# A change to a kernel

A Trainium2 kernel in raw Bass. Each change is traced through the code before it is run; then its result is given, and at the end why.

## The inputs

From the reference program:

~~~python
D_MODEL = 1024
BATCH = 1
SEQ = 1024
DEPTH = 2
DEC_BATCH = 8
DEC_SEQ = 1
PAST_LEN = 4096
PAGE_SIZE = 128
H_A = 8
DH_A = 64
W_A = H_A * DH_A
FORGET_BIAS = 2.0
H_B = 8
KV_B = 2
DH_B = 64
G_B = H_B // KV_B
W_B = H_B * DH_B
H_I = 8
D_I = 64
TOPK_MAX = 256
D_C = 512
CONV_W = 31
P_DIM = 256
N_BRANCH = 3
Q_BLOCK = 128
ROPE_THETA = 500000.0
ROT_DIM = DH_B // 4
DN_ALPHA = (2 * DEPTH) ** 0.25
DN_BETA = (8 * DEPTH) ** -0.25
LN_EPS = 1e-5
SPLIT_SIZES = (W_A, W_A, W_A, H_A, W_A,
               W_B, KV_B * DH_B, KV_B * DH_B, H_I * D_I, D_I, H_I, W_B,
               2 * D_C, D_C,
               N_BRANCH * D_MODEL)
D_IN = sum(SPLIT_SIZES)
kernel_name = "fox_dsa_conformer_gated_hybrid_step"
_drawn_inputs = setup_inputs
def setup_inputs(seed: int = 0) -> dict:
    key = jax.random.key(seed)
    ks = jax.random.split(key, 26)
    f32 = jnp.float32
    n_pages = PAST_LEN // PAGE_SIZE
    n_used = DEC_BATCH * n_pages
    n_phys = n_used + max(1, n_used // 4)
    def nrm(k, shape, scale):
        return scale * jax.random.normal(k, shape, f32)
    page_table = jax.random.permutation(ks[0], n_phys)[:n_used].reshape(DEC_BATCH, n_pages).astype(jnp.int32)
    return {
        'x_prompt': nrm(ks[1], (BATCH, SEQ, D_MODEL), 1.0),
        'x_sample': nrm(ks[2], (DEC_BATCH, DEC_SEQ, D_MODEL), 1.0),
        'cache_fox_kv': nrm(ks[3], (DEPTH, n_phys, PAGE_SIZE, 2, H_A, DH_A), 1.0),
        'cache_fox_logf': jax.nn.log_sigmoid(FORGET_BIAS + nrm(ks[4], (DEPTH, n_phys, PAGE_SIZE, H_A), 1.0)),
        'cache_dsa_kv': nrm(ks[5], (DEPTH, n_phys, PAGE_SIZE, 2, KV_B, DH_B), 1.0),
        'cache_dsa_idx_k': nrm(ks[6], (DEPTH, n_phys, PAGE_SIZE, D_I), 1.0),
        'state_conv': nrm(ks[7], (DEPTH, DEC_BATCH, CONV_W - 1, D_C), 0.5),
        'page_table': page_table,
        'p_prompt': nrm(ks[8], (DEPTH, BATCH, SEQ, P_DIM), 1.0),
        'p_sample': nrm(ks[9], (DEPTH, DEC_BATCH, DEC_SEQ, P_DIM), 1.0),
        'w_in': nrm(ks[10], (DEPTH, D_MODEL, D_IN), D_MODEL ** -0.5),
        'b_f': FORGET_BIAS + nrm(ks[11], (DEPTH, H_A), 0.1),
        'w_a': nrm(ks[12], (DEPTH, W_A, D_MODEL), DN_BETA * W_A ** -0.5),
        'w_b': nrm(ks[13], (DEPTH, W_B, D_MODEL), DN_BETA * W_B ** -0.5),
        'w_c': nrm(ks[14], (DEPTH, D_C, D_MODEL), DN_BETA * D_C ** -0.5),
        'w_out': nrm(ks[15], (DEPTH, D_MODEL, D_MODEL), DN_BETA * D_MODEL ** -0.5),
        'ln_g': 1.0 + nrm(ks[16], (DEPTH, D_MODEL), 0.02),
        'ln_b': nrm(ks[17], (DEPTH, D_MODEL), 0.02),
        'conv_w': nrm(ks[18], (DEPTH, CONV_W, D_C), CONV_W ** -0.5),
        'conv_b': nrm(ks[19], (DEPTH, D_C), 0.02),
        'conv_ln_g': 1.0 + nrm(ks[20], (DEPTH, D_C), 0.02),
        'conv_ln_b': nrm(ks[21], (DEPTH, D_C), 0.02),
        'w_pe': nrm(ks[22], (DEPTH, P_DIM, D_MODEL), P_DIM ** -0.5),
        'w_pe_gate': nrm(ks[23], (DEPTH, D_MODEL, D_MODEL), D_MODEL ** -0.5),
    }
def setup_inputs(seed=0):
    import zlib
    import numpy as np
    out = dict(_drawn_inputs(seed))
    spreads = {}
    factors = {'cache_fox_logf': 8.0,
     'cache_dsa_kv': 7.073,
     'cache_dsa_idx_k': 7.577,
     'w_b': 4.43,
     'conv_b': 8.0,
     'conv_ln_g': 8.0,
     'conv_ln_b': 8.0}
    for name, (base, spread) in spreads.items():
        noise = np.random.default_rng([zlib.crc32(name.encode()), seed]).standard_normal(out[name].shape)
        drawn = base * np.exp(spread * noise) if base else spread * noise
        out[name] = __import__('jax').numpy.asarray(drawn.astype(out[name].dtype))
    for name, factor in factors.items():
        out[name] = (out[name] * factor).astype(out[name].dtype)
    return out
~~~

## The kernel

This version passes the check below. Parts that the changes do not touch are left out, as marked.

~~~python
from contextlib import ExitStack, contextmanager
import concourse.bass as bass
from concourse import mybir
F32 = mybir.dt.float32
BF16 = mybir.dt.bfloat16
I32 = mybir.dt.int32
ALU = mybir.AluOpType
ACT = mybir.ActivationFunctionType
AX = mybir.AxisListType.X
RED = bass.bass_isa.ReduceOp
P = 128
D, SEQ, DEPTH, DB, PAGE = 1024, 1024, 2, 8, 128
NPG = 4096 // PAGE
NG = NPG + 1
H, DH, KV = 8, 64, 2
W = H * DH
TOPK = 256
CW = 31
PD = 256
NT = SEQ // P
TOK = SEQ + DB
KT = D // P
# ... lines 23 to 27 left out
QB, KB, VB, QI, KI, WI, GB = 2056, 2568, 2696, 2824, 3336, 3400, 3408
# ... lines 29 to 32 left out
def rows(t):
    return P if t < NT else DB
def cols(t):
    return slice(t * P, t * P + rows(t))
class Tick:
    def __init__(self, sem):
        self.sem, self.n = sem, 0
    def on(self, ins):
        self.n += 1
        return ins.then_inc(self.sem, 1)
class Weave:
    def __init__(self, bg=None):
        self.bg = bg or {"slots": 0}
        self.next = {}
    def at(self, name, eng, done, of):
        self.upto(name, eng, self.bg["slots"] * done // of)
    def upto(self, name, eng, k):
        k = min(k + self.bg.get("lead", {}).get(name, 0), self.bg["slots"])
        if name in self.bg:
            for n in range(self.next.get(name, 0), k):
                self.bg[name](eng, n)
# ... lines 54 to 59 stand in the diff
        sems = {}
        stage_sems = ExitStack()
        gathered = [ctx.enter_context(nc.semaphore(f"gathered{h}")) for h in range(2)]
        def S(name):
            if name not in sems:
                sems[name] = stage_sems.enter_context(nc.semaphore(name))
            return sems[name]
        @contextmanager
        def stage():
# ... lines 69 to 81 left out
            stage_sems.close()
            sems.clear()
        def sb(c, name, shape, dt=F32):
            return c.enter_context(nc.sbuf_tensor(name, shape, dt))
        PS = ctx.enter_context(nc.psum_tensor("PS", [P, 8, 512], F32))
        small = sb(ctx, "small", [P, C_SEL - C_CAUS])
        ident = sb(ctx, "ident", [P, P])
# ... lines 89 to 97 left out
        with stage() as c0:
            block = c0.enter_context(nc.Block())
            @block.sync
            def _(sp):
                sp.dma_start(y_p[0], io["x_prompt"][0]).then_inc(S("init_x"), 16)
                sp.dma_start(y_s[:, 0], io["x_sample"][:, 0]).then_inc(S("init_x"), 16)
                sp.dma_start(small[:, :], io["consts"][:, C_CAUS:C_SEL]).then_inc(S("init_c"), 16)
                sp.dma_start(ident[:, :], io["consts"][:, C_ID:C_ID + P]).then_inc(S("init_c"), 16)
                sp.dma_start(ptab[:, :], io["page_table"].rearrange("(o b) n -> o (b n)", o=1)).then_inc(S("init_c"), 16)
                sp.wait_ge(S("init_x"), 32)
                sp.wait_ge(S("init_c"), 48)
            @block.vector
            def _(dv):
                dv.wait_ge(S("init_c"), 48)
                dv.tensor_scalar(ptab[:, :], ptab[:, :], 0, io["cache_fox_kv"].shape[1] - 1, ALU.max, ALU.min) \
                    .then_inc(S("init_v"), 1)
                dv.memset(first_row[:, :], 0.0).then_inc(S("init_v"), 1)
                dv.tensor_copy(idb[:, :], ident[:, :]).then_inc(S("init_v"), 1)
                dv.tensor_copy(causb[:, :], caus).then_inc(S("init_v"), 1)
        def bank(b, w=512, r=P):
            return PS[0:r, b, 0:w]
        def turn_x(l, xT):
            with stage() as c:
# ... lines 121 to 123 left out
                def _(sp):
                    for t in range(NT + 1):
                        if t >= 3:
                            sp.wait_ge(S("x_turned"), t - 2)
                        src = y_p[0, cols(t), :] if t < NT else y_s[:, 0, :]
                        sp.dma_start(xt[t % 3][0:rows(t), :], src).then_inc(S(f"x_load{t % 3}"), 16)
# ... lines 130 to 144 left out
                def _(dv):
                    for t in range(NT + 1):
                        dv.wait_ge(S("x_turned"), t + 1)
                        dv.tensor_copy(xT[:, 0:4, cols(t)], src(t, 0)).then_inc(S("x_out_v"), 1)
                @block.scalar
                def _(act):
                    for t in range(NT + 1):
                        act.wait_ge(S("x_turned"), t + 1)
                        act.copy(xT[:, 4:8, cols(t)], src(t, 1)).then_inc(S("x_out_a"), 1)
        def project(name, l, xT, chunks, bg=None):
# ... lines 155 to 177 left out
            for j, (c, t) in enumerate(jobs):
                q = slot_of[j] % 3 if j in slot_of else 3
                stored_before[j] = (q, store_n[q])
                store_n[q] += 16 * len(chunks[c]["store"](t)) if "store" in chunks[c] else 0
            with stage() as c_:
                wb = [sb(c_, f"{name}_w{i}", [P, KT, 512]) for i in range(min(2, len(chunks)))]
                tmp = [sb(c_, f"{name}_t{i}", [P, 512]) for i in range(3)]
                rt = sb(c_, f"{name}_r", [P, 4, H, 8])
                W_ = Weave(bg(c_) if bg else None)
                block = c_.enter_context(nc.Block())
                pieces = [sum(1 for _ in ch["cols"]) for ch in chunks]
                def tile_of(j):
                    c, t = jobs[j]
                    ch = chunks[c]
# ... lines 192 to 196 left out
                def _(sp):
                    def load(c):
                        if c >= 2:
                            sp.wait_ge(S(f"{name}_mm"), (c - 1) * (NT + 1))
                        at = 0
# ... lines 202 to 231 left out
                def _(pe):
                    def turn(j):
# ... lines 234 to 249 left out
                        ins.then_inc(S(f"{name}_turned"), 1)
                    for j, (c, t) in enumerate(jobs):
# ... lines 252 to 262 left out
                        ins.then_inc(S(f"{name}_mm"), 1)
# ... lines 264 to 269 left out
                def _(act):
                    for j, (c, t) in enumerate(jobs):
                        ch = chunks[c]
                        w = sum(w for _, w in ch["cols"])
                        act.wait_ge(S(f"{name}_mm"), j + 1)
                        if j in slot_of and slot_of[j] >= 3:
                            jp = tmp_jobs[slot_of[j] - 3]
                            chp = chunks[jobs[jp][0]]
                            if has(jp, "turn"):
                                act.wait_ge(S(f"{name}_turned"), turned[jp] + 1)
# ... lines 280 to 287 left out
                def _(pool):
                    W_.end("pool", pool)
                @block.vector
                def _(dv):
# ... lines 292 to 301 left out
                    def tout(j):
# ... lines 303 to 307 left out
                        dv.wait_ge(S(f"{name}_turned"), k + 1)
# ... lines 309 to 312 left out
                    for j in range(J):
                        mid(j)
                        if j >= 1:
                            tout(j - 1)
# ... lines 317 to 322 stand in the diff
                v = tile[:, first:first + heads * DH].rearrange("p (h d) -> p h d", d=DH)
                x1, x2 = v[:, :, 0:8], v[:, :, 8:16]
# ... lines 325 to 335 left out
            return mid
        def times(Y):
# ... lines 338 to 344 stand in the diff
            with stage() as c:
                Pb = [sb(c, f"{name}_P{i}", [P, SEQ]) for i in range(2)]
                PTb = [sb(c, f"{name}_PT{i}", [P, 512]) for i in range(4)]
                mn = sb(c, f"{name}_mn", [P, 4])
# ... lines 349 to 355 stand in the diff
                def sc(j, w):
                    return PS[:, 2 * (j % 2):2 * (j % 2) + 2, :].rearrange("p a n -> p (a n)")[:, 0:w]
                def copy_turned(eng, j, parity):
                    for G in range(g0[j], g0[j + 1]):
# ... lines 360 to 365 left out
                        copy = eng.tensor_copy if parity else eng.copy
                        copy(PTb[G % 4][:, 0:n], PS[:, 4 + parity, 0:n]).then_inc(S(f"{name}_pt{parity}"), 1)
                @block.sync
# ... lines 369 to 374 stand in the diff
                        W_.at("sp", sp, j + 1, J)
                    W_.end("sp", sp)
                @block.gpsimd
                def _(pool):
                    W_.end("pool", pool)
# ... lines 380 to 576 left out
                def _(act):
                    parts = [(P, slice(0, NT)), (DB, slice(NT, NT + 1))]
                    act.wait_ge(S("lf_nabs"), 2)
                    for r, s in parts:
                        act.activation(nx[0:r, s, :], nx[0:r, s, :], ACT.Exp).then_inc(S("lf_exp"), 1)
                    act.wait_ge(S("lf_exp"), 2)
                    for r, s in parts:
                        act.activation(nx[0:r, s, :], nx[0:r, s, :], ACT.Ln, bias=1.0).then_inc(S("lf_ln"), 1)
        def pages(eng, n, k):
            _, vals = nc.values_load_multi_w_load_instructions(
# ... lines 587 to 589 left out
        def fox_bias(l, SFX):
            L0 = DB * NPG // 8
            def bg(c):
# ... lines 593 to 595 left out
                ones = sb(c, "dones", [P, P])
                tick = Tick(S("fb_tick"))
                def sp(eng, k):
                    if k == 0:
                        eng.dma_start(tri[:, :], io["consts"][:, C_LOW:C_LOW + P]).then_inc(S("fb_c"), 16)
                        eng.dma_start(ones[:, :], io["consts"][:, C_TRI + P:C_TRI + 2 * P]).then_inc(S("fb_c"), 16)
                def act(eng, k):
                    if k < L0:
                        b, g = k * 8 // NPG, k * 8 % NPG
                        for i, v in enumerate(pages(eng, k * 8, 8)):
                            eng.dma_start(LF[:, b, g + i, :], io["cache_fox_logf"][l, v]).then_inc(S("fb_lf"), 16)
                def pe(eng, k):
                    i = k - L0 - 2
                    if 0 <= i < 4:
                        if i == 0:
                            eng.wait_ge(S("fb_c"), 32)
                            eng.wait_ge(S("fb_lf"), 16 * DB * NPG)
# ... lines 613 to 616 left out
                        eng.matmul(PS[:, 7, :], ones[:, :], lf, start=True, stop=True).then_inc(S("fb_mm"), 1)
                def link(eng, ins):
                    tick.on(ins)
                    eng.wait_ge(tick.sem, tick.n)
# ... lines 621 to 640 left out
        def fox_decode(l, SFX, yT, bs, tag):
# ... lines 642 to 652 left out
            def bg(c):
# ... lines 654 to 662 left out
                ones = sb(c, f"fones{tag}", [P, P])
# ... lines 664 to 671 left out
                def sp(eng, k):
                    if k == 0:
                        eng.dma_start(ones[:, :], io["consts"][:, C_TRI + P:C_TRI + 2 * P]).then_inc(S("fd_c"), 16)
# ... lines 675 to 681 left out
                    if k < n * NGR:
# ... lines 683 to 688 left out
                        if g == 8:
                            if i >= 1:
                                eng.wait_ge(S("fd_s"), i)
                            eng.dma_start(kn[0:1, :], z[l, bs[i]:bs[i] + 1, KA:KA + W]).then_inc(S("fd_kn"), 16)
                    for G in range(n * NVG):
# ... lines 694 to 701 left out
                        if g == 4:
                            if i >= 1:
                                eng.wait_ge(S("fd_av"), i)
                            eng.dma_start(vn[0:1, :], z[l, bs[i]:bs[i] + 1, VA:VA + W]).then_inc(S("fd_vn"), 16)
# ... lines 706 to 712 left out
                def act(eng, k):
# ... lines 714 to 720 left out
                    if k % NGR == 7 and 2 <= k // NGR <= n + 1:
# ... lines 722 to 726 left out
                        for p in range(VG):
                            eng.copy(Us[32 * p:32 * p + H, :], PS[32 * p:32 * p + H, 7, :]).then_inc(S("fd_u"), 1)
                def pe(eng, k):
                    if k % NGR == 8 and 2 <= k // NGR <= n + 1:
                        turned(eng, k // NGR - 2)
                    for i in range(max(k // NGR - 2, 0), min(k // NGR, n)):
                        values(eng, i, k - (i + 1) * NGR)
# ... lines 734 to 762 left out
                def link(eng, ins):
                    tick.on(ins)
                    eng.wait_ge(tick.sem, tick.n)
# ... lines 766 to 823 left out
        OFF = [P * b * (b + 1) // 2 for b in range(NT + 1)]
        def index_prompt(qT, kiT, wi, pen, bg):
            jobs = [(b, h) for b in range(2, NT) for h in range(H)]
            NB = NT - 2
            with stage() as c:
# ... lines 829 to 837 left out
                W_ = Weave(bg(c))
# ... lines 839 to 842 left out
                def _(sp):
                    W_.end("sp", sp)
                @block.gpsimd
                def _(pool):
                    W_.end("pool", pool)
# ... lines 848 to 885 left out
                    def link(ins):
                        tick.on(ins)
                        dv.wait_ge(tick.sem, tick.n)
# ... lines 889 to 944 left out
        def index_decode(l, rank):
# ... lines 946 to 952 left out
            def bg(c):
# ... lines 954 to 956 left out
                qT = sb(c, "qiTd", [P, DB, H])
# ... lines 958 to 962 left out
                ones = sb(c, "iones", [P, P])
# ... lines 964 to 970 left out
                def sp(eng, k):
                    if k == 0:
                        eng.dma_start(tri[:, :], io["consts"][:, C_TRI:C_TRI + P]).then_inc(S("id_c"), 16)
                        eng.dma_start(ones[:, :], io["consts"][:, C_TRI + P:C_TRI + 2 * P]).then_inc(S("id_c"), 16)
# ... lines 975 to 993 left out
                def pe(eng, k):
# ... lines 995 to 1025 left out
                    if B0 <= k < E0:
                        eng.wait_ge(S("id_c1"), k - B0 + 1)
                        eng.matmul(PS[:, 7, 0:DB], ones[:, :], c1[:, :], start=True, stop=True).then_inc(S("id_cnt"), 1)
                    if k == E0:
# ... lines 1030 to 1033 left out
                        eng.matmul(PS[:, 7, 0:DB], ones[:, :], c1[:, :], start=True, stop=True).then_inc(S("id_pre"), 1)
                        eng.wait_ge(S("id_kept"), 1)
                        eng.matmul(PS[:, 5, 0:NQ], tri[:, :], ef, start=True, stop=True)
                        eng.matmul(PS[:, 6, 0:NQ], ones[:, :], ef, start=True, stop=True).then_inc(S("id_pre"), 1)
                def act(eng, k):
                    G = k - 3
                    if 0 <= G < len(groups):
                        eng.wait_ge(S("id_turn"), G + 1)
                        if G >= 1:
                            eng.wait_ge(S("id_mm"), G)
                        eng.copy(kpT[:, :], PS[:, 4, :]).then_inc(S("id_tout"), 1)
# ... lines 1045 to 1050 left out
                def link(eng, ins):
                    tick.on(ins)
                    eng.wait_ge(tick.sem, tick.n)
# ... lines 1054 to 1132 left out
        RW = 16
        PER = io["cache_dsa_kv"].shape[1] * PAGE
        MARK = 128
        def dsa_list(l, rank):
            def bg(c):
                tri = sb(c, "ltri", [P, RW])
# ... lines 1139 to 1145 stand in the diff
                ra, rb = [sb(c, f"l{x}", [P, DB, NG]) for x in ("ra", "rb")]
                ri = sb(c, "lri", [P, DB, NG], I32)
                ha = [sb(c, f"lha{i}", [P, NG, RW], BF16) for i in range(2)]
                hb = sb(c, "lhb", [P, NG, RW])
                mv = [sb(c, f"lmv{i}", [P, 3, NG, RW], BF16) for i in range(2)]
# ... lines 1151 to 1154 left out
                def sp(eng, k):
                    if k == 0:
                        eng.dma_start(own[:, :], io["consts"][:, C_TRI:C_TRI + P]).then_inc(S("dl_c"), 16)
                        eng.dma_start(ones[:, :], io["consts"][:, C_TRI + P:C_TRI + 2 * P]).then_inc(S("dl_c"), 16)
# ... lines 1159 to 1161 left out
                    if k == START + DB + 1:
                        eng.wait_ge(S("dl_row"), 2)
                        with nc.allow_non_contiguous_dma("sixteen numbers at a time"):
                            for col, src in ((C_ROW, row), (C_NEW, new)):
                                eng.dma_start(z[l, :, col:col + TOPK].rearrange("b (a r) -> a b r", a=RW), src[:, :, :]) \
                                    .then_inc(S("dl_st"), 16)
                        eng.wait_ge(S("dl_st"), 32)
# ... lines 1169 to 1181 stand in the diff
                    tick.on(ins)
                    eng.wait_ge(tick.sem, tick.n)
                def dv(dv, k):
                    if k == 5:
# ... lines 1186 to 1204 stand in the diff
                        link(dv, dv.scalar_tensor_tensor(out=ra[:, :, :], in0=rank[:, :, :], scalar=-1.0, in1=rb[:, :, :],
                                                         op0=ALU.add, op1=ALU.subtract))
                    i = k - START
                    if 0 <= i < DB:
# ... lines 1209 to 1219 left out
                        dv.tensor_tensor(mv[i % 2][:, 2], hb[:, :, :],
                                         vals[:, i, :, 2].unsqueeze(2).to_broadcast([P, NG, RW]), ALU.mult) \
                            .then_inc(S("dl_hot"), 1)
# ... lines 1223 to 1229 stand in the diff
                                                         op0=ALU.mult, op1=ALU.add))
                        link(dv, dv.tensor_tensor(row[:, :, :], got[:, 0], row[:, :, :], ALU.add))
                        dv.tensor_scalar(row[:, :, :], row[:, :, :], float(DEPTH * PER - 1), None, ALU.min) \
# ... lines 1233 to 1236 left out
        def dsa_decode(l, oa):
            LATE = 12
            def bg(c):
# ... lines 1240 to 1246 left out
                kT = sb(c, "dkT", [P, DB, 256])
# ... lines 1248 to 1322 left out
                def act(eng, k):
# ... lines 1324 to 1328 left out
                    if i == 5:
                        for r in range(2):
                            eng.wait_ge(S("dd_nm"), 1)
                            eng.activation(Pd[:, r, :], PS[:, 7, 256 * r:256 * r + 256], ACT.Exp, bias=nm[:, r:r + 1],
                                           scale=DH ** -0.5, accum_out=rs[:, r:r + 1]).then_inc(S("dd_exp"), 1)
                def link(eng, ins):
                    tick.on(ins)
                    eng.wait_ge(tick.sem, tick.n)
                def dv(dv, k):
# ... lines 1338 to 1348 left out
                    if i == 4:
                        dv.wait_ge(S("dd_mm"), 4)
                        link(dv, dv.tensor_reduce(m1[:, :], PS[:, 7, :].rearrange("p (r n) -> p r n", r=2), AX, ALU.max))
                        dv.tensor_scalar(nm[:, :], m1[:, :], -DH ** -0.5, None, ALU.mult).then_inc(S("dd_nm"), 1)
# ... lines 1353 to 1366 left out
        def gate_decode(G8, yTd, oa, ya, yb):
            with stage() as c:
# ... lines 1369 to 1372 left out
                def _(sp):
                    sp.wait_ge(S("gd_ot"), 1)
                    for n in range(KV):
                        for b in range(DB):
                            q = 32 * n + 4 * b
                            sp.dma_start(ybs[b, 4 * n:4 * n + 4, :], ot[q:q + 4, 64 * n:64 * n + 64]) \
                                .then_inc(S("gd_st"), 16)
                    sp.wait_ge(S("gd_st"), 16 * KV * DB)
                    sp.dma_start(Yb[:, :], ybs[:, :, :].rearrange("b h d -> b (h d)")).then_inc(S("gd_Y"), 16)
                @block.vector
                def _(dv):
# ... lines 1384 to 1386 left out
                    dv.tensor_tensor(Yb[:, :], Yb[:, :], G8[1][:, :], ALU.mult).then_inc(S("gd_b"), 1)
                    dv.wait_ge(S("gd_t"), 2)
                    src = [PS[:, i, :].rearrange("p (k q) -> p k q", k=4)[:, :, 0:DB] for i in range(2)]
                    dv.tensor_tensor(ya[:, :, cols(NT)], src[0], yTd[:, :, :], ALU.mult).then_inc(S("gd_y"), 1)
                    dv.tensor_copy(yb[:, :, cols(NT)], src[1]).then_inc(S("gd_y"), 1)
# ... lines 1392 to 1402 left out
        def conv_weights(l, uT, cwT, cb):
            def bg(c):
                cw = sb(c, "cw", [CW, W])
                def sp(eng, k):
                    if k == 0:
                        eng.dma_start(cw[:, :], io["conv_w"][l]).then_inc(S("cw_load"), 16)
                        with nc.allow_non_contiguous_dma("512 biases"):
                            eng.dma_start(cb[:, :], io["conv_b"][l, :].rearrange("(f p) -> p f", p=P)) \
                                .then_inc(S("cw_b"), 16)
                        eng.wait_ge(S("cw_b"), 16)
                def pe(eng, k):
                    if k == 4:
                        eng.wait_ge(S("cw_load"), 16)
                        for f in range(4):
                            ins = eng.transpose(PS[:, 6, f * P:f * P + CW], cw[:, f * P:(f + 1) * P], ident[0:CW, 0:CW])
                        ins.then_inc(S("cw_turned"), 1)
                def dv(eng, k):
                    if k == 0:
                        eng.memset(uT[:, :, 0:U0], 0.0).then_inc(S("cw_zero"), 1)
# ... lines 1422 to 1427 left out
        def conv_taps(uT, cwT, cb, cv, taps):
            def bg(c):
                tick = Tick(S("cv_tap"))
                def dv(eng, k):
# ... lines 1432 to 1437 left out
                    else:
                        tick.on(eng.scalar_tensor_tensor(out=cv[f][:, :], in0=uT[:, f, w:w + SEQ],
                                                         scalar=cwT[:, f, w:w + 1], in1=cv[f][:, :],
# ... lines 1441 to 1447 stand in the diff
                sv = [sb(c, f"sv{i}", [4 * U0, W]) for i in range(2)]
                gb = sb(c, "cgb", [P, 2, W])
# ... lines 1450 to 1456 stand in the diff
                        sp.dma_start(sv[i][:, :], io["state_conv"][l, 4 * i:4 * i + 4].rearrange("b w n -> (b w) n")) \
                            .then_inc(S("cv_c"), 16)
# ... lines 1459 to 1464 stand in the diff
                    pe.wait_ge(S("cv_c"), 32)
                    for i in range(2):
# ... lines 1467 to 1470 left out
                    for t in [NT] + list(range(NT)):
# ... lines 1472 to 1476 left out
                            pe.wait_ge(S("cv_read"), n - 1)
                        for f in range(4):
# ... lines 1479 to 1484 stand in the diff
                        r = DB if n == 0 else P
                        t = NT if n == 0 else n - 1
                        act.wait_ge(S("cv_mv"), n + 1)
# ... lines 1488 to 1499 stand in the diff
                            s = PS[:, 1 + i, f * P:f * P + 4 * U0].rearrange("p (b w) -> p b w", b=4)
                            link(dv.tensor_tensor(cdm[:, 4 * i:4 * i + 4, 0:U0], s,
                                                  cwT[:, f, 0:U0].unsqueeze(1).to_broadcast([P, 4, U0]), ALU.mult))
                        link(dv.tensor_scalar(cdm[:, :, U0], ud[:, f, :], cwT[:, f, U0:CW], None, ALU.mult))
# ... lines 1504 to 1507 left out
                    for n in range(NT + 1):
# ... lines 1509 to 1515 left out
                        dv.tensor_scalar(mv[0:r, 1:2], mv[0:r, 1:2], EPS, None, ALU.add).then_inc(S("cv_mv"), 1)
                        dv.wait_ge(S("cv_sd"), n + 1)
                        link(dv.reciprocal(sd[0:r, 1:2], sd[0:r, 0:1]))
                        dv.tensor_scalar(y, src, mv[0:r, 0:1], sd[0:r, 1:2], ALU.subtract, ALU.mult) \
                            .then_inc(S("cv_read"), 1)
# ... lines 1521 to 1526 stand in the diff
            JQ = len(jobs) // 6
            brw = [io["w_a"], io["w_b"], io["w_c"]]
            with stage() as c:
                wg = [sb(c, f"wg{i}", [P, KT, 512]) for i in range(2)]
# ... lines 1531 to 1575 left out
                def _(act):
                    for j in range(len(jobs)):
                        act.wait_ge(S("mg_g"), j + 1)
                        if j >= 2:
                            act.wait_ge(S("mg_acc"), j - 1)
                        act.activation(sg[j % 2], PS[:, 2 * (j % 4), 0:TC], ACT.Sigmoid).then_inc(S("mg_s"), 1)
# ... lines 1582 to 1596 left out
        def turn_h(h, dst):
            with stage() as c:
# ... lines 1599 to 1613 left out
                def _(dv):
                    for t in range(NT + 1):
                        dv.wait_ge(S("th_t"), t + 1)
                        dv.tensor_copy(dst[0][:, :, cols(t)], src(t, 0)).then_inc(S("th_v"), 1)
                @block.scalar
                def _(act):
                    for t in range(NT + 1):
                        act.wait_ge(S("th_t"), t + 1)
                        act.copy(dst[1][:, :, cols(t)], src(t, 1)).then_inc(S("th_a"), 1)
        def mix(l, mT, h, wo, wg, we, Y):
            with stage() as c:
                free = Y[:, 0:NT, :].rearrange("p t n -> p (t n)")
                xt = [free[:, i * D:(i + 1) * D] for i in range(2)]
                gb = free[:, 2 * D:4 * D].rearrange("p (a n) -> p a n", a=2)
                bs = sb(c, "lbs", [P, 2, 6])
                mv = sb(c, "lmv", [P, 2])
# ... lines 1630 to 1632 left out
                def _(sp):
                    sp.dma_start(gb[:, 0, :], io["ln_g"][l, :].partition_broadcast(P)).then_inc(S("mx_g"), 16)
                    sp.dma_start(gb[:, 1, :], io["ln_b"][l, :].partition_broadcast(P)).then_inc(S("mx_g"), 16)
                    for t in range(NT + 1):
# ... lines 1637 to 1639 left out
                        sp.dma_start(xt[t % 2][0:rows(t), :], src).then_inc(S(f"mx_x{t % 2}"), 16)
# ... lines 1641 to 1658 left out
                def _(act):
                    for t in range(NT + 1):
                        r = rows(t)
                        act.wait_ge(S("mx_mv"), t + 1)
                        act.activation(sd[0:r, 0:1], mv[0:r, 1:2], ACT.Sqrt).then_inc(S("mx_sd"), 1)
                @block.vector
                def _(dv):
                    tick = Tick(S("mx_tick"))
                    def link(ins):
                        tick.on(ins)
                        dv.wait_ge(tick.sem, tick.n)
                    dv.wait_ge(S("mx_g"), 32)
                    for t in range(NT + 1):
# ... lines 1672 to 1682 left out
                        dv.tensor_scalar(mv[0:r, 1:2], mv[0:r, 1:2], EPS, None, ALU.add).then_inc(S("mx_mv"), 1)
# ... lines 1684 to 1688 left out
        def embed(l, hT, h, wgs, we, Y):
            with stage() as c:
                pt = [sb(c, f"ep{i}", [P, PD]) for i in range(2)]
# ... lines 1692 to 1695 left out
                def store(sp, t):
                    sp.wait_ge(S("em_y"), t + 1)
                    dst = y_p[0, cols(t), :] if t < NT else y_s[:, 0, :]
                    sp.dma_start(dst, sg[t % 2][0:rows(t), :]).then_inc(S(f"em_st{t % 2}"), 16)
                @block.sync
                def _(sp):
                    sp.dma_start(wgs[1], io["w_pe_gate"][l, D // 2:D, :].rearrange("(k p) n -> p k n", p=P)) \
                        .then_inc(S("em_w"), 16)
                    for t in range(NT + 1):
# ... lines 1705 to 1707 left out
                        sp.dma_start(pt[t % 2][0:rows(t), :], src).then_inc(S(f"em_p{t % 2}"), 16)
# ... lines 1709 to 1776 left out
        def to(dst, scale=None):
            def out_(dv, src, t):
                d = dst[:, :, cols(t)]
                if scale is None:
                    return dv.tensor_copy(d, src)
                return dv.tensor_scalar(d, src, scale, None, ALU.mult)
# ... lines 1783 to 1785 left out
        def layer(l):
            with ExitStack() as L:
                xT = sb(L, "xT", [P, KT, TOK])
                turn_x(l, xT)
                with ExitStack() as c:
                    Y = sb(c, "Y", [P, NT + 1, W])
                    G8 = [sb(c, "G8a", [DB, W])]
                    yTd = sb(c, "yTd", [P, 4, DB])
                    rank = sb(c, "rank", [P, DB, NG])
                    oa = sb(c, "oa", [P, KV, DB, H // KV])
                    with ExitStack() as f:
                        SFX = f.enter_context(nc.sbuf_tensor("SFX", [P, DB, NG, H], F32, side="right"))
                        fox(l, xT, Y, SFX, yTd)
                        y = [sb(c, "ya", [P, 4, TOK])]
                        project("ga", l, xT, [gate(GA, Y, G8[0][:, :], y[0])],
                                bg=fox_decode(l, SFX, yTd, FOX_B[1], "b"))
                    with ExitStack() as v:
                        def right(name, shape, keep=v):
                            return keep.enter_context(nc.sbuf_tensor(name, shape, F32, side="right"))
                        ud, cwT, cb = right("ud", [P, 4, DB]), right("cwT", [P, 4, CW]), right("cb", [P, 4])
                        cv = [right(f"cv{i}", [P, SEQ]) for i in range(4)]
# ... lines 1807 to 1817 stand in the diff
                    mT = sb(c, "mT", [P, KT, TOK])
                    wo = sb(c, "wo", [P, KT, D])
                    merge(l, xT, y, mT, wo, Y)
                    wg, we = sb(c, "ewg", [P, KT // 2, D]), sb(c, "ewe", [P, 2, D])
# ... lines 1822 to 1826 left out
        FOX_B = [list(range(0, 6)), [6, 7]]
        TAPS = [range(0, 84), range(84, 4 * CW)]
        def gate(col, Y, g8, y):
            return dict(cols=[(col, W)], func=ACT.Silu, mid=times(Y), turn=full, out=to(y),
                        keep=lambda t: g8 if t == NT else None)
        def fox(l, xT, Y, SFX, yTd):
            with ExitStack() as c:
                qT = sb(c, "qT", [P, 4, TOK])
                kT = sb(c, "kT", [P, 4, TOK])
# ... lines 1836 to 1845 left out
                project("pf", l, xT, [
                    dict(cols=[(QA, W)], turn=full, out=to(qT, -DH ** -0.5), store=keep_z(l, QA, W)),
                    dict(cols=[(KA, W)], turn=full, out=to(kT), store=store(0, KA)),
                    dict(cols=[(VA, W)], keep=lambda t: V[0:rows(t), t, :], store=store(1, VA)),
                    dict(cols=[(FA, H)], keep=lambda t: fa[0:rows(t), t, :]),
                ], bg=fox_bias(l, SFX))
# ... lines 1852 to 1859 stand in the diff
                vb = sb(c, "vb", [P, NT + 1, P])
                pen = sb(c, "pen", [P, OFF[NT]])
                inner = ExitStack()
# ... lines 1863 to 1880 left out
                project("pi", l, xT, [
# ... lines 1882 to 1886 left out
                    dict(cols=[(VB, P)], keep=lambda t: vb[0:rows(t), t, :], store=store_vb),
                    dict(cols=[(WI, H)], keep=lambda t: wi[0:rows(t), t, :], store=keep_z(l, WI, H)),
                ], bg=taps(TAPS[0]))
                index_prompt(qT, kiT, wi, pen, index_decode(l, rank))
                inner.close()
# ... lines 1892 to 1900 stand in the diff
                    return [(out[11][l, :, U0 - 1, :], lambda v: v)]
                return [(out[10][l, 0], lambda v: v[P - U0:P, :])] if t == NT - 1 else []
            def u_out(dv, src, t):
                return dv.tensor_copy(ud[:, :, :] if t == NT else uT[:, :, U0 + t * P:U0 + (t + 1) * P], src)
            project("pu", l, xT, [
                dict(cols=[(GLU_G, W)], func=ACT.Sigmoid, keep=lambda t: Y[0:rows(t), t, :]),
                dict(cols=[(GLU_A, W)], mid=times(Y), turn=full, out=u_out, store=store_u)],
                bg=conv_weights(l, uT, cwT, cb))
# ... lines 1909 to 1944 left out
    arrays, io = {}, {}
# ... lines 1946 to 1948 left out
        io[name] = nc.dram_tensor(f"in_{name}_dram", a.shape, _mybir.dt.from_np(a.dtype), kind="ExternalInput").ap()
# ... lines 1950 to 1955 left out
~~~

## The check

Each version is built for the chip and then run in the instruction-level simulator with its race detector on. The run must end, and the outputs must be finite and agree with the reference within bounds. A version can fail by a data race, a semaphore race, a deadlock, NaN or inf, wrong values, a read of memory that it has not written, or a refusal by the build. The simulator fills memory that was never written with NaN and refuses most reads of bytes that still belong to an earlier tile.

## Change 1, to the kernel above

~~~diff
--- before.py
+++ after.py
@@ -54,6 +54,18 @@
         self.next[name] = max(k, self.next.get(name, 0))
     def end(self, name, eng):
         self.upto(name, eng, self.bg["slots"])
+class Weaves:
+    def __init__(self, bgs):
+        self.all = [Weave(b) for b in bgs]
+    def at(self, name, eng, done, of):
+        for w in self.all:
+            w.at(name, eng, done, of)
+    def first(self, name, eng):
+        for w in self.all:
+            w.upto(name, eng, 0)
+    def end(self, name, eng):
+        for w in self.all:
+            w.end(name, eng)
 def program(nc, io, out, z, ybs):
     ctx = ExitStack()
     with ctx:
@@ -317,6 +329,62 @@
                         W_.at("dv", dv, j + 1, J)
                     tout(J - 1)
                     W_.end("dv", dv)
+        def gate_tiles(name, l, xT, col, G, g8):
+            def bg(c):
+                w = sb(c, f"{name}_w", [P, KT, W])
+                def sp(eng, k):
+                    if k == 0:
+                        for q in range(4):
+                            eng.dma_start(w[:, 2 * q:2 * q + 2, :],
+                                          io["w_in"][l, 2 * q * P:(2 * q + 2) * P, col:col + W].rearrange("(k p) n -> p k n", p=P)) \
+                                .then_inc(S(f"{name}_w{q}"), 16)
+                def pe(eng, t):
+                    if t <= NT:
+                        if t >= 1:
+                            eng.wait_ge(S(f"{name}_raw"), t)
+                        for k in range(KT):
+                            if t == 0 and k % 2 == 0:
+                                eng.wait_ge(S(f"{name}_w{k // 2}"), 16)
+                            ins = eng.matmul(PS[0:rows(t), 7, :], xT[:, k, cols(t)], w[:, k, :],
+                                             start=(k == 0), stop=(k == KT - 1))
+                        ins.then_inc(S(f"{name}_mm"), 1)
+                def act(eng, k):
+                    t = k - 1
+                    if 0 <= t <= NT:
+                        eng.wait_ge(S(f"{name}_mm"), t + 1)
+                        eng.copy(G[:, t, :] if t < NT else g8, PS[0:rows(t), 7, :]).then_inc(S(f"{name}_raw"), 1)
+                return dict(slots=NT + 2, lead={"sp": 1, "pe": 1, "act": 1}, sp=sp, pe=pe, act=act)
+            return bg
+        def gate_turn(name, G, g8, Y, y):
+            with stage() as c:
+                block = c.enter_context(nc.Block())
+                @block.scalar
+                def _(act):
+                    for t in range(NT):
+                        act.activation(G[:, t, :], G[:, t, :], ACT.Silu).then_inc(S(f"{name}_silu"), 1)
+                    act.activation(g8, g8, ACT.Silu).then_inc(S(f"{name}_silu"), 1)
+                @block.tensor
+                def _(pe):
+                    for t in range(NT):
+                        pe.wait_ge(S(f"{name}_mul"), t + 1)
+                        if t >= 4:
+                            pe.wait_ge(S(f"{name}_out"), t - 3)
+                        for f in range(4):
+                            ins = pe.transpose(PS[:, t % 4, f * P:(f + 1) * P], G[:, t, f * P:(f + 1) * P], ident[:, :])
+                        ins.then_inc(S(f"{name}_turned"), 1)
+                @block.vector
+                def _(dv):
+                    def out_(t):
+                        dv.wait_ge(S(f"{name}_turned"), t + 1)
+                        dv.tensor_copy(y[:, :, cols(t)], PS[:, t % 4, :].rearrange("p (f q) -> p f q", f=4)) \
+                            .then_inc(S(f"{name}_out"), 1)
+                    for t in range(NT):
+                        dv.wait_ge(S(f"{name}_silu"), t + 1)
+                        dv.tensor_tensor(G[:, t, :], G[:, t, :], Y[:, t, :], ALU.mult).then_inc(S(f"{name}_mul"), 1)
+                        if t >= 2:
+                            out_(t - 2)
+                    out_(NT - 2)
+                    out_(NT - 1)
         def rope(heads, first=0, dup=None):
             def mid(dv, tick, tile, t, rt):
                 r = rows(t)
@@ -338,7 +406,7 @@
             def mid(dv, tick, tile, t, rt):
                 return dv.tensor_tensor(tile, tile, Y[0:rows(t), t, :], ALU.mult)
             return mid
-        def attend(name, qT, kT, v_of, Y, fill, add_of, causal, bg=None):
+        def attend(name, qT, kT, v_of, Y, fill, add_of, causal, bgs=()):
             jobs = [(h, b) for h in range(H) for b in range(NT)]
             grp = [(j, g) for j, (h, b) in enumerate(jobs) for g in range((b + 4) // 4)]
             g0 = [sum(1 for jj, _ in grp if jj < j) for j in range(len(jobs) + 1)]
@@ -349,7 +417,7 @@
                 rs = sb(c, f"{name}_rs", [P, 4])
                 ri = sb(c, f"{name}_ri", [P, 4])
                 nc_b = [sb(c, f"{name}_nc{i}", [P, SEQ]) for i in range(2)] if fill else None
-                W_ = Weave(bg(c) if bg else None)
+                W_ = Weaves([bg(c) for bg in bgs])
                 J = len(jobs)
                 extra = fill(c, Pb[0]) if fill else None
                 block = c.enter_context(nc.Block())
@@ -369,6 +437,7 @@
                 def _(sp):
                     if fill:
                         extra["load"](sp)
+                    W_.first("sp", sp)
                     for j in range(J):
                         if j >= 1:
                             sp.wait_ge(S(f"{name}_min"), j)
@@ -1139,7 +1208,7 @@
                 own = sb(c, "lown", [P, P])
                 ones = sb(c, "lones", [P, P])
                 pt = sb(c, "lpt", [P, DB, NPG], I32)
-                cut = sb(c, "lcut", [P, 2, DB, NPG], I32)
+                cut = sb(c, "lcut", [P, DB, NPG], I32)
                 part = sb(c, "lpart", [P, 1])
                 iota = sb(c, "liota", [P, 2, RW])
                 vals = sb(c, "lvals", [P, DB, NG, 3])
@@ -1169,13 +1238,13 @@
                 def pe(eng, k):
                     if k == 4:
                         eng.wait_ge(S("dl_c"), 48)
-                        eng.matmul(PS[:, 7, 480:480 + RW], ones[:, :], own[:, 0:RW], start=True, stop=True) \
+                        eng.matmul(PS[:, 6, 480:480 + RW], ones[:, :], own[:, 0:RW], start=True, stop=True) \
                             .then_inc(S("dl_iota"), 1)
                     i = k - START - 1
                     if 0 <= i < DB:
                         eng.wait_ge(S("dl_hot"), 2 * i + 2)
                         for g in range(NG):
-                            ins = eng.matmul(PS[0:RW, 7, 48 * i:48 * i + 48], ha[i % 2][:, g, :], mv[i % 2][:, :, g, :],
+                            ins = eng.matmul(PS[0:RW, 6, DH + 48 * i:DH + 48 * i + 48], ha[i % 2][:, g, :], mv[i % 2][:, :, g, :],
                                              start=(g == 0), stop=(g == NG - 1))
                         ins.then_inc(S("dl_mm"), 1)
                 def link(eng, ins):
@@ -1186,19 +1255,19 @@
                         dv.wait_ge(S("dl_c"), 48)
                         link(dv, dv.tensor_scalar(pt[:, :, :], pt[:, :, :], 0, io["cache_dsa_kv"].shape[1] - 1,
                                                   ALU.max, ALU.min))
-                        tick.on(dv.tensor_scalar(cut[:, 0], pt[:, :, :], 127, None, ALU.bitwise_and))
-                        tick.on(dv.tensor_scalar(cut[:, 1], pt[:, :, :], 7, None, ALU.arith_shift_right))
+                        link(dv, dv.tensor_scalar(cut[:, :, :], pt[:, :, :], 127, None, ALU.bitwise_and))
+                        tick.on(dv.tensor_scalar(pt[:, :, :], pt[:, :, :], 7, None, ALU.arith_shift_right))
                         link(dv, dv.tensor_reduce(part[:, :], own[:, :], AX, ALU.add))
                         link(dv, dv.tensor_scalar(part[:, :], part[:, :], -1.0, float(P), ALU.mult, ALU.add))
                         link(dv, dv.memset(vals[:, :, :, :], 0.0))
                         tick.on(dv.tensor_scalar(vals[:, :, 0:NPG, 0], vals[:, :, 0:NPG, 0], part[:, :], None, ALU.add))
-                        for e in range(2):
-                            tick.on(dv.tensor_copy(vals[:, :, 0:NPG, 1 + e], cut[:, e]))
+                        for e, digits in enumerate((cut, pt)):
+                            tick.on(dv.tensor_copy(vals[:, :, 0:NPG, 1 + e], digits[:, :, :]))
                         link(dv, dv.tensor_scalar(vals[:, :, NPG, 2], vals[:, :, NPG, 2], float(MARK), None, ALU.add))
                     if k == 6:
                         dv.wait_ge(S("dl_iota"), 1)
-                        tick.on(dv.tensor_scalar(iota[:, 0, :], PS[:, 7, 480:480 + RW], -1.0, None, ALU.add))
-                        link(dv, dv.tensor_scalar(iota[:, 1, :], PS[:, 7, 480:480 + RW], -1.0, float(RW), ALU.add, ALU.mult))
+                        tick.on(dv.tensor_scalar(iota[:, 0, :], PS[:, 6, 480:480 + RW], -1.0, None, ALU.add))
+                        link(dv, dv.tensor_scalar(iota[:, 1, :], PS[:, 6, 480:480 + RW], -1.0, float(RW), ALU.add, ALU.mult))
                         link(dv, dv.tensor_scalar(ri[:, :, :], rank[:, :, :], float(TOPK - 1), None, ALU.add))
                         link(dv, dv.tensor_scalar(ri[:, :, :], ri[:, :, :], RW - 1, None, ALU.bitwise_and))
                         link(dv, dv.tensor_copy(rb[:, :, :], ri[:, :, :]))
@@ -1223,7 +1292,7 @@
                         dv.wait_ge(S("dl_hot"), 2 * i + 2)
                     if k == START + DB + 1:
                         dv.wait_ge(S("dl_mm"), DB)
-                        got = PS[0:RW, 7, 0:48 * DB].rearrange("a (b v r) -> a v b r", b=DB, v=3)
+                        got = PS[0:RW, 6, DH:DH + 48 * DB].rearrange("a (b v r) -> a v b r", b=DB, v=3)
                         dv.tensor_scalar(new[:, :, :], got[:, 2], float(MARK), None, ALU.is_ge).then_inc(S("dl_row"), 1)
                         link(dv, dv.tensor_scalar(row[:, :, :], got[:, 2], float(P * P), first_row[0:RW, :], ALU.mult, ALU.add))
                         link(dv, dv.scalar_tensor_tensor(out=row[:, :, :], in0=got[:, 1], scalar=float(P), in1=row[:, :, :],
@@ -1441,7 +1510,7 @@
                                                          op0=ALU.mult, op1=ALU.add))
                 return dict(slots=len(taps), dv=dv)
             return bg
-        def conv(l, cv, ud, cwT, cb, Y):
+        def conv(l, cv, ud, cwT, cb, Y, bg):
             with stage() as c:
                 cd = sb(c, "cd", [P, 4, DB])
                 cdm = sb(c, "cdm", [P, DB, CW])
@@ -1450,7 +1519,11 @@
                 bs = sb(c, "cbs", [P, 6])
                 mv = sb(c, "cmv", [P, 2])
                 sd = sb(c, "csd", [P, 2])
+                W_ = Weave(bg(c))
                 block = c.enter_context(nc.Block())
+                @block.gpsimd
+                def _(pool):
+                    W_.end("pool", pool)
                 @block.sync
                 def _(sp):
                     for i in range(2):
@@ -1459,6 +1532,7 @@
                     sp.dma_start(gb[:, 0, :], io["conv_ln_g"][l, :].partition_broadcast(P)).then_inc(S("cv_g"), 16)
                     sp.dma_start(gb[:, 1, :], io["conv_ln_b"][l, :].partition_broadcast(P)).then_inc(S("cv_g"), 16)
                     sp.dma_start(out[11][l, :, 0:U0 - 1, :], io["state_conv"][l, :, 1:U0, :]).then_inc(S("cv_st"), 16)
+                    W_.end("sp", sp)
                     sp.wait_ge(S("cv_st"), 16)
                 @block.tensor
                 def _(pe):
@@ -1479,6 +1553,8 @@
                             src = cd[:, f, :] if t == NT else cv[f][:, cols(t)]
                             ins = pe.transpose(PS[0:r, 4 + n % 2, f * P:(f + 1) * P], src, ident[:, :])
                         ins.then_inc(S("cv_tt"), 1)
+                        W_.at("pe", pe, n + 1, NT + 1)
+                    W_.end("pe", pe)
                 @block.scalar
                 def _(act):
                     for n in range(NT + 1):
@@ -1488,12 +1564,15 @@
                         act.activation(sd[0:r, 0:1], mv[0:r, 1:2], ACT.Sqrt).then_inc(S("cv_sd"), 1)
                         act.wait_ge(S("cv_ln"), n + 1)
                         act.activation(Y[0:r, t, :], Y[0:r, t, :], ACT.Silu).then_inc(S("cv_y"), 1)
+                        W_.at("act", act, n + 1, NT + 1)
+                    W_.end("act", act)
                 @block.vector
                 def _(dv):
                     tick = Tick(S("cv_tick"))
                     def link(ins):
                         tick.on(ins)
                         dv.wait_ge(tick.sem, tick.n)
+                    W_.upto("dv", dv, 1)
                     dv.wait_ge(S("cv_wt"), 2)
                     for f in range(4):
                         for i in range(2):
@@ -1521,6 +1600,8 @@
                         dv.wait_ge(S("cv_read"), n + 1)
                         link(dv.tensor_tensor(y, y, gb[0:r, 0, :], ALU.mult))
                         dv.tensor_tensor(y, y, gb[0:r, 1, :], ALU.add).then_inc(S("cv_ln"), 1)
+                        W_.at("dv", dv, n + 1, NT + 1)
+                    W_.end("dv", dv)
         def merge(l, xT, yT, mT, wo, Y):
             TC = TOK // 3
             jobs = [(hf, br, f, c) for hf in range(2) for br in range(3) for f in range(4) for c in range(3)]
@@ -1807,11 +1888,17 @@
                         with ExitStack() as u:
                             uT = right("uT", [P, 4, U0 + SEQ], u)
                             glu(l, xT, Y, uT, ud, cwT, cb)
-                            sparse(l, xT, Y, rank, lambda taps: conv_taps(uT, cwT, cb, cv, taps))
-                        y.append(sb(c, "yb", [P, 4, TOK]))
-                        G8.append(sb(c, "G8b", [DB, W]))
-                        project("gb", l, xT, [gate(GB, Y, G8[1][:, :], y[1])], bg=dsa_decode(l, oa))
-                        conv(l, cv, ud, cwT, cb, Y)
+                            G8.append(sb(c, "G8b", [DB, W]))
+                            with ExitStack() as g:
+                                G = []
+                                def gates():
+                                    u.close()
+                                    G.append(right("G", [P, NT, W], g))
+                                    return G[0]
+                                sparse(l, xT, Y, rank, lambda taps: conv_taps(uT, cwT, cb, cv, taps), gates, G8[1][:, :])
+                                y.append(sb(c, "yb", [P, 4, TOK]))
+                                gate_turn("gt", G[0], G8[1][:, :], Y, y[1])
+                        conv(l, cv, ud, cwT, cb, Y, dsa_decode(l, oa))
                     y.append(sb(c, "yc", [P, 4, TOK]))
                     project("gc", l, xT, [dict(cols=[(GC, W)], func=ACT.Silu, mid=times(Y), turn=full, out=to(y[2]))])
                     gate_decode(G8, yTd, oa, y[0], y[1])
@@ -1852,8 +1939,8 @@
                 log_forget(l, fa, logf, SFX)
                 attend("fx", lambda h: qT[head_rows(h), h // 2, :], lambda h: kT[head_rows(h), h // 2, :],
                        lambda h, i: V[:, i, h * DH:(h + 1) * DH], Y, fox_fill(logf), None, True,
-                       bg=fox_decode(l, SFX, yTd, FOX_B[0], "a"))
-        def sparse(l, xT, Y, rank, taps):
+                       bgs=[fox_decode(l, SFX, yTd, FOX_B[0], "a")])
+        def sparse(l, xT, Y, rank, taps, gates, g8):
             with ExitStack() as c:
                 qT = sb(c, "sqT", [P, 4, TOK])
                 kbT = sb(c, "kbT", [P, KV, TOK])
@@ -1892,9 +1979,11 @@
                 project("pb", l, xT, [
                     dict(cols=[(QB, W)], mid=rope(H), turn=full, out=to(qT, -DH ** -0.5), store=keep_z(l, QB, W))],
                         bg=taps(TAPS[1]))
+                G = gates()
                 attend("sp", lambda h: qT[head_rows(h), h // 2, :], lambda h: kbT[head_rows(h), h // 4, :],
                        lambda h, i: vb[:, i, (h // 4) * DH:(h // 4 + 1) * DH], Y, None,
-                       lambda b: pen[:, OFF[b]:OFF[b + 1]], False, bg=dsa_list(l, rank))
+                       lambda b: pen[:, OFF[b]:OFF[b + 1]], False,
+                       bgs=[gate_tiles("gb", l, xT, GB, G, g8), dsa_list(l, rank)])
         def glu(l, xT, Y, uT, ud, cwT, cb):
             def store_u(t):
                 if t == NT:
~~~

### Trace

**Step 1. Hunks in order.**
- `Weaves`: runs several `Weave` objects; `first` calls `upto(...,0)`.
- `gate_tiles`: background for `attend`. SBUF `gb_w` [128,8,512], PSUM bank 7, semaphores `gb_w0..3`, `gb_mm`, `gb_raw`, result in `G` and `g8`.
- `gate_turn`: new stage, banks 0 to 3, semaphores `gt_silu`, `gt_mul`, `gt_turned`, `gt_out`.
- `attend`: takes `bgs`; SP calls `W_.first`.
- `dsa_list`: `cut` halves, `pt` is shifted in place, PSUM moves from bank 7 to bank 6 at columns 64 to 448 and 480 to 496.
- `conv`: takes `dsa_decode` as background on all five engines.
- `layer`: `uT` closes early, `G` takes its place on the right, `G8b` and `yb` move, project "gb" goes.
- `fox` and `sparse` pass lists.

**Step 2. Weave counts.** `slots` is 10 and the leads are 1. `W_.first("sp", sp)` gives k = 0 + 1, so SP slot 0 issues four weight loads before `sp.wait_ge(S(f"{name}_min"), j)`. With J = 64, done = 1 gives 0 + 1: slot 0 on PE. Done = 32 gives 6 slots, and done = 58 reaches 10. PE handles t = 0..8 and slot 9 does nothing; ACT slot 0 does nothing and slots 1..9 copy t = 0..8. All nine tiles are covered.

**Step 3. Handshake on bank 7.** PE slot t waits for `gb_raw` ≥ t, and ACT slot t supplies the t-th increment after `gb_mm` ≥ t, supplied by PE slot t-1. At t = 1: PE waits for raw 1; ACT slot 1 needs mm 1, from PE slot 0. At t = 8: raw 8 comes from ACT slot 8, which needs PE slot 7. No cycle exists within the background. Could ACT be held before its own weave point by PE work after PE's weave point? Both PE and ACT weave calls in `attend` are in left-out lines, so this stays a risk rather than a finding.

**Step 4. Operands of the gate matmuls.** Each pair of K tiles waits on its own weight semaphore at 16 before first use. Output `PS[0:rows(t), 7, :]` is one full bank, 512 fp32. A fresh `start` comes only after ACT has read the last tile. `dsa_list`'s printed lines no longer use bank 7. Destination `G[:, t, :]` is [128,512]; for t = 8 the source is [8,512] and `g8` is [8,512].

**Step 5. In-place digits.** `link(... cut ... bitwise_and)` waits until `cut` is done before the shift writes `pt`. The shift is only ticked, but `link(dv, dv.tensor_reduce(part...` waits for tick.n, which includes it. The later copies from `cut` and `pt` into `vals` follow that wait and the memset link. Digits 1 and 2 keep their order: 127-mask, then shift. This closes.

**Step 6. Bank 6 columns.** For i = 0 the range is 64 to 112; for i = 7 it is 400 to 448. `got` reads `DH:DH + 48 * DB` = 64 to 448, and the iota at 480 to 496 stays clear. Shapes agree. Columns 0 to 63 are left free, which suits one [128,64] attention output, but `attend`'s output lines are left out.

**Step 7. Bank 6 sharing.** If attention accumulates there, two questions arise. First, the Trainium skill says that `start` clears the written-bits of the whole bank on the quadrants touched. Each list group opens and closes inside one slot, and clearing bits does not clear data, so finished list rows survive later attention starts. Damage needs a list slot inserted inside an open attention group. Second, DVE reads such as `PS[:, 6, 480:480 + RW]` could meet PE writes elsewhere in bank 6; the Trainium skill says different engines on one bank and quadrant collide even at disjoint columns. The printed code does not show which bank the attention output uses, or where the PE weave sits. This is the largest open risk, and it cannot be followed to a failure.

**Step 8. `gate_turn`.** DVE multiplies tile t after `gt_silu` ≥ t+1; PE turns it after `gt_mul` ≥ t+1. PE t = 4 reuses bank 0 after `gt_out` ≥ 1; DVE does `out_(0)` at t = 2. At t = 7 PE needs out 4, issued by DVE after mul 6. The final two outs drain 6 and 7. No cycle. Row tile 8 gets only Silu in `g8`, and `gate_decode` multiplies by `G8[1]` and writes `yb[:, :, cols(NT)]`, so the unturned columns are written there.

**Step 9. Lifetimes.** `gates()` runs after project "pb", whose `taps(TAPS[1])` is the last reader of `uT`. `uT` is 4·1054·4 = 16864 bytes; `G` is 16384, so the right side shrinks. `G` lives through `gate_turn`. `yb` is allocated after `sparse` releases its left tiles. `Y` is read by `gate_turn` before `conv` writes it, in separate stages.

**Step 10. Space in the sparse attention.** Known bytes: xT 33024, Y 18432, G8a and G8b 4096, yTd, rank and oa 1440, ya 16512, ud, cwT and cb 640, cv 16384, G 16384, sparse tiles 16512 + 8256 + 4608 + 18432, attention 16432, `gb_w` 16384, list about 20364. The sum is about 207900 of about 212,800. Globals printed (ident, small at least 512, ptab, idb, causb) take about 2.5 KB. The unseen remainder must stay near 2.5 KB; halving `cut` saves 1024. It fits on the visible terms, narrowly; the total cannot be fully formed.

**Step 11. `conv` with `dsa_decode`.** Printed conv banks are 1, 2, 4 and 5. Printed `dsa_decode` use is bank 7; its others are left out. DVE runs slot 0 early; PE, ACT and DVE each weave after n, after the increments the others need for that n (`cv_tt`, `cv_sd`, `cv_mv`/`cv_read`/`cv_ln`). SP weaves after its loads. The rows it needs were stored and waited for by `eng.wait_ge(S("dl_st"), 32)` in an earlier stage. Space eases: project buffers of about 23 KB give way to about 9 KB.

**Step 12. Weighing.** No printed line gives a certain fault. The riskiest new access is list traffic in bank 6 beside attention; byte ranges are kept apart by `DH + 48 * i`, while bank-level ordering is unseen. The next risks are space and the PE/ACT handshake. The forecast is a pass, with a bank conflict the leading alternative.

Verdict before the run: it passes the check (chance of passing: 64 in 100).

### Result

The version failed with a data race.

~~~text
PsumBankConflict: PSUM bank conflict (core 0): DVE READ(PS) and the earlier PE WRITE(PS) both use PSUM bank 6, partitions 0-31, and nothing orders them: the earlier instruction is PE instruction #3034 and engine DVE is only synchronized with PE instructions through #3033.
Prior Instruction I-20123 :  PE Matmult wait:S[dl_c]>=48 out=[dt.float32@PS_set+3552:[[4096, 128], [1, 16]]] in=[dt.float32@lown_set:[[128, 128], [1, 16]], dt.float32@lones_set:[[128, 128], [1, 128]]] start_tensor_calc=True stop_tensor_calc=True tile_size=(128, 128) tile_position=(0, 0)  update:S[dl_iota]++1
Current Instruction I-21404 : DVE TensorScalarPtr wait:S[sp_tick]>=17 out=[dt.float32@Y_set+128:[[4608, 128], [1, 64]]] in=[dt.float32@PS_set+3072:[[4096, 128], [1, 64]], dt.float32@sp_ri_set:[[4, 128], [1, 1]]] op0=AluOpType.mult reverse0=False op1=AluOpType.bypass reverse1=False apply_transpose=False is_tensor_scalar_addr=False is_scalar_tensor_tensor=False is_tensor_tensor_scan=False negate_second_output=False  update:S[sp_y]++1
~~~

## Trying a fix

Step 7 suspected this sharing but did not find the fault: list traffic and attention reads share bank 6 with nothing between them. Offset 3552 is column 480, written by the `dl_iota` matmul, PE #3034. Offset 3072 is column 0, read by DVE under `sp_tick` towards `sp_y`, synchronized only through #3033.

~~~diff
--- before.py
+++ after.py
@@ -59,6 +59,9 @@
         self.all = [Weave(b) for b in bgs]
     def at(self, name, eng, done, of):
+        k = sum(w.bg["slots"] for w in self.all) * done // of
         for w in self.all:
-            w.at(name, eng, done, of)
+            if k >= 0:
+                w.upto(name, eng, k)
+            k -= w.bg["slots"]
     def first(self, name, eng):
         for w in self.all:
@@ -340,4 +343,6 @@
                                 .then_inc(S(f"{name}_w{q}"), 16)
                 def pe(eng, t):
+                    if t == NT + 1:
+                        eng.wait_ge(S(f"{name}_raw"), NT + 1)
                     if t <= NT:
                         if t >= 1:
@@ -1239,5 +1244,5 @@
                     if k == 4:
                         eng.wait_ge(S("dl_c"), 48)
-                        eng.matmul(PS[:, 6, 480:480 + RW], ones[:, :], own[:, 0:RW], start=True, stop=True) \
+                        eng.matmul(PS[:, 7, 480:480 + RW], ones[:, :], own[:, 0:RW], start=True, stop=True) \
                             .then_inc(S("dl_iota"), 1)
                     i = k - START - 1
@@ -1245,5 +1250,5 @@
                         eng.wait_ge(S("dl_hot"), 2 * i + 2)
                         for g in range(NG):
-                            ins = eng.matmul(PS[0:RW, 6, DH + 48 * i:DH + 48 * i + 48], ha[i % 2][:, g, :], mv[i % 2][:, :, g, :],
+                            ins = eng.matmul(PS[0:RW, 7, 48 * i:48 * i + 48], ha[i % 2][:, g, :], mv[i % 2][:, :, g, :],
                                              start=(g == 0), stop=(g == NG - 1))
                         ins.then_inc(S("dl_mm"), 1)
@@ -1267,6 +1272,6 @@
                     if k == 6:
                         dv.wait_ge(S("dl_iota"), 1)
-                        tick.on(dv.tensor_scalar(iota[:, 0, :], PS[:, 6, 480:480 + RW], -1.0, None, ALU.add))
-                        link(dv, dv.tensor_scalar(iota[:, 1, :], PS[:, 6, 480:480 + RW], -1.0, float(RW), ALU.add, ALU.mult))
+                        tick.on(dv.tensor_scalar(iota[:, 0, :], PS[:, 7, 480:480 + RW], -1.0, None, ALU.add))
+                        link(dv, dv.tensor_scalar(iota[:, 1, :], PS[:, 7, 480:480 + RW], -1.0, float(RW), ALU.add, ALU.mult))
                         link(dv, dv.tensor_scalar(ri[:, :, :], rank[:, :, :], float(TOPK - 1), None, ALU.add))
                         link(dv, dv.tensor_scalar(ri[:, :, :], ri[:, :, :], RW - 1, None, ALU.bitwise_and))
@@ -1293,5 +1298,5 @@
                     if k == START + DB + 1:
                         dv.wait_ge(S("dl_mm"), DB)
-                        got = PS[0:RW, 6, DH:DH + 48 * DB].rearrange("a (b v r) -> a v b r", b=DB, v=3)
+                        got = PS[0:RW, 7, 0:48 * DB].rearrange("a (b v r) -> a v b r", b=DB, v=3)
                         dv.tensor_scalar(new[:, :, :], got[:, 2], float(MARK), None, ALU.is_ge).then_inc(S("dl_row"), 1)
                         link(dv, dv.tensor_scalar(row[:, :, :], got[:, 2], float(P * P), first_row[0:RW, :], ALU.mult, ALU.add))
~~~

The list leaves bank 6 for bank 7, and `Weaves.at` now runs all gate slots before the list's proportional slots. The wait for `gb_raw` at 9 orders the last ACT copy before the list's first matmul. Both remain inside attention and SBUF is unchanged. The list's slots lie closer together, which could close a waiting cycle in left-out lines, and `conv` beside `dsa_decode` may hide a second bank conflict. A pass is somewhat likelier than not. Chance of passing: 66 in 100.

The patched version passed the check.

The run confirms that the two backgrounds can share bank 7 one after the other; the patched version was not run on a chip. The patch cures the fault, since the list no longer touches attention's bank. It gives up the overlap of gate tiles with list slots, and the list's move to bank 6. The new pacing and the wait on `gb_raw` were not tested apart from each other.

## Why change 1 failed

The bank rule decides the case: a TensorE write and a VectorE read in one bank and quadrant need a wait between them, even at disjoint columns. The Trainium skill's PSUM page says that such accesses, when they overlap in time, raise `PSUM_COLLISION`, and that the read can return wrong data. Before the change the list had bank 7, which no attention access used.

The trace in hindsight. Step 7 had the right suspicion and left it unresolved: "The printed code does not show which bank the attention output uses". Elimination gives the bank. `sc` takes banks 0 to 3, `copy_turned` reads 4 and 5 through `PS[:, 4 + parity, 0:n]`, and `gate_tiles` fills all of bank 7. Only bank 6 remains, and the new `DH +` offset leaves exactly 64 columns for the output.

The ordering could then have been tested: list slot 4 on PE waits for `dl_c` alone, and DVE's wait for `dl_iota` comes only in slot 6. No printed wait keeps that matmul away from DVE's output reads. The output reads and the PE weave call stand in left-out lines; the message shows that no wait there orders the two either. Step 12 nevertheless forecast a pass, setting "byte ranges are kept apart by `DH + 48 * i`" beside an ordering that it called unseen, although by the bank rule that step 7 had itself cited separate columns do not count.

In step 10 the list's 20364 bytes do not follow: the printed tiles add up to 20164, before those left out. The first run got past the build, and the patched version passed with the same tiles, so space was not a fault.

To carry over. When a change moves background work into another PSUM bank, list every bank the host stage uses, by elimination if need be. Disjoint columns do not help: accesses by two different engines among TensorE, ScalarE and VectorE to one bank and quadrant must be ordered by waits, directly or through other instructions.
